# A change to a kernel

A Trainium2 kernel in raw Bass. Each change is traced through the code before it is run; then its result is given, and at the end why.

## The inputs

From the reference program:

~~~python
D_MODEL = 1024
BATCH = 1
SEQ = 1024
DEPTH = 1
N_MIXERS = 2
N_HGRN_LAYERS = (DEPTH + N_MIXERS - 1) // N_MIXERS
N_ATTN_LAYERS = (DEPTH - 1 + N_MIXERS - 1) // N_MIXERS
HGRN_HEAD_DIM = 128
HGRN_HEADS = D_MODEL // HGRN_HEAD_DIM
HGRN_CHUNK = 64
ATTN_HEADS = 16
ATTN_HEAD_DIM = D_MODEL // ATTN_HEADS
DILATED_GROUPS = ((128, 1), (512, 4), (2048, 16))
N_GROUPS = len(DILATED_GROUPS)
ATTN_BLOCK = 128
MLP_HIDDEN = 4 * D_MODEL
NORM_EPS = 1e-6
MIX_WIDTH = D_MODEL
CONV_WIDTH = MIX_WIDTH // 2
CONV_GROUPS = 8
CONV_K = 3
RET_WIDTH = MIX_WIDTH - CONV_WIDTH
RET_HEADS = 4
RET_HEAD_DIM = RET_WIDTH // RET_HEADS
RET_CHUNK = 128
ROPE_BASE = 10000.0
D_FF = 4 * D_MODEL
IN_COLS = 3 * CONV_WIDTH + 4 * RET_WIDTH
_drawn_inputs = setup_inputs
def setup_inputs(seed=0):
    out = dict(first_inputs(seed))
    for name, value in second_inputs(seed + 1).items():
        if name != "x":
            out[name + "_2"] = value
    return out
def setup_inputs(seed=0):
    import zlib
    import numpy as np
    out = dict(_drawn_inputs(seed))
    spreads = {}
    factors = {'hgrn_out_norm': 3.254, 'ret_norm_g_2': 3.215, 'norm_mlp': 2.721, 'conv_norm_g_2': 2.883}
    for name, (base, spread) in spreads.items():
        noise = np.random.default_rng([zlib.crc32(name.encode()), seed]).standard_normal(out[name].shape)
        drawn = base * np.exp(spread * noise) if base else spread * noise
        out[name] = __import__('jax').numpy.asarray(drawn.astype(out[name].dtype))
    for name, factor in factors.items():
        out[name] = (out[name] * factor).astype(out[name].dtype)
    return out
~~~

## The kernel

This version passes the check below. Parts that the changes do not touch are left out, as marked.

~~~python
from contextlib import ExitStack
import numpy as np
import concourse.bass as bass
from concourse import mybir
ALU = mybir.AluOpType
ACT = mybir.ActivationFunctionType
F32 = mybir.dt.float32
F32R = mybir.dt.float32r
U8 = mybir.dt.uint8
P = 128
D = 1024
S = 1024
# ... lines 13 to 21 left out
WINO_GROUPS = 6
# ... lines 23 to 33 left out
UP_PAIRS = FF // (2 * P)
MLP_PAIRS = UP_PAIRS + PAIRS * WINO_GROUPS
# ... lines 36 to 70 left out
    at = RET_ORDER.index(name)
# ... lines 72 to 92 left out
def at(g, step, first):
    return g * step + first
def build(nc, stream, x_t, gains, conv_w, lower_bound, head_rows, head_scalars, rope, ident_in, ones_in, masks_in, out_t):
    with ExitStack() as ctx:
        cursor = [(nc.sbuf_base + 63) // 64 * 64]
        def place(name, shape, dtype=F32, at=None):
            size = int(np.prod(shape[1:])) * (1 if dtype == U8 else 4)
            if at is None:
# ... lines 101 to 107 left out
        def sem(name):
            return ctx.enter_context(nc.semaphore(name))
        KB = 1024
# ... lines 111 to 115 left out
        w_raw = place("w_raw", [P, 2, KT, P])
# ... lines 117 to 135 left out
        ones = place("ones", [P, 3])
        gain = place("gain", [P, 9, KT])
        lb = place("lb", [P, 5, KT])
        cw = place("cw", [P, 3, CONV_TILES])
        tok_rms = place("tok_rms", [P, 2, NB, 2])
        G_MIX1, G_MLP1, G_MIX2, G_MLP2, G_FINAL, G_OUT1, G_OUT2, G_END1, G_END1_MIX2 = range(9)
        ho = place("hgrn_o", [P, KT, S], at=at_r1)
        a = at_r1 + 32 * KB
        h_v_t = [place(f"hgrn_v_t{b}", [P, S], at=a + b * 28 * KB) for b in range(2)]
        h_kq = [place(f"hgrn_kq{b}", [P, 2, S], at=a + 4 * KB + b * 12 * KB) for b in range(2)]
        h_k, h_q = [t[:, 0] for t in h_kq], [t[:, 1] for t in h_kq]
        h_s = [place(f"hgrn_scores{b}", [P, NB, BLK], at=a + 12 * KB + b * 12 * KB) for b in range(2)]
        a = at_x
        h_d = [place("hgrn_f", [P, S], at=a)]
        b = a + 4 * KB
        for n in range(1, LEVELS):
            h_d.append(place(f"hgrn_decay{2 ** n}", [P, S >> n], at=b))
            b += max((S >> n) * 4, 32)
        h_v = place("hgrn_v", [P, NB, P], at=a + 12 * KB)
        h_k_t = place("hgrn_k_t", [P, NB, P], at=a + 16 * KB)
        h_state = place("hgrn_state", [P, NB, P], at=a + 20 * KB)
        h_mix = place("hgrn_mixed", [P, NB // 2, BLK], at=a + 24 * KB)
        masks = place("masks", [P, 2, LEVELS - 1, BLK], U8, at=a + 28 * KB)
        op_hi = [place(f"wino{n}_hi", [P, 2, HALF], F32R, at=at_r1 + n * 8 * KB) for n in range(7)]
        op_lo = [place(f"wino{n}_lo", [P, 2, HALF], F32R, at=at_r1 + n * 8 * KB + 4 * KB) for n in range(7)]
        op_raw = [place(f"wino{n}", [P, 2, HALF], at=at_r1 + n * 8 * KB + 4 * KB) for n in range(7)]
        stage = place("stage", [P, 4, HALF], at=at_r1 + 56 * KB)
        stage_b11, stage_b12 = stage[:, 0:2], stage[:, 2:4]
        at_more = (at_inv, at_sum)
        more_hi = [place(f"w_more_hi{slot}", [P, 6, P], F32R, at=at_more[slot]) for slot in range(2)]
        s34_lo = [place(f"w_s34_lo{slot}", [P, 4, P], F32R, at=at_sig + slot * 2 * KB) for slot in range(2)]
        s12 = [place(f"w_s12_{slot}", [P, 4, P], at=at_w_lo + (slot * KT + 4) * P * 4) for slot in range(2)]
        s34 = [place(f"w_s34_{slot}", [P, 4, P], at=at_sig + slot * 2 * KB) for slot in range(2)]
        a22_lo = [place(f"w_a22_lo{slot}", [P, 2, P], F32R, at=at_more[slot] + 3 * KB) for slot in range(2)]
        at_xop = [at_r0 + n * KB for n in (0, 8, 32, 40, 64, 72, 80)]
        xop_hi = [place(f"xop{n}_hi", [P, 2, HALF], F32R, at=at_xop[n]) for n in range(7)]
        xop_lo = [place(f"xop{n}_lo", [P, 2, HALF], F32R, at=at_xop[n] + 4 * KB) for n in range(7)]
        xop_raw = [place(f"xop{n}", [P, 2, HALF], at=at_xop[n] + 4 * KB) for n in range(7)]
        x_sq = place("x_sq", [P, NH, HALF], at=at_xop[T4])
        x_raw = place("x_raw", [P, KT, S], at=at_r0 + 32 * KB)
        last_sq = place("last_sq", [P, HALF], at=at_sig + 2 * KB)
        plain_raw = place("plain_raw", [P, KT, S], at=at_r1 + 32 * KB)
        ro = place("ret_o", [P, HEADS2, S], at=at_r1)
        a = at_r1 + 16 * KB
        r_s = place("ret_scores", [P, NB, BLK], at=a)
        r_k_t = place("ret_k_t", [P, NB, P], at=a + 4 * KB)
        r_v = place("ret_v", [P, NB, P], at=a + 8 * KB)
        r_state = place("ret_state", [P, NB, P], at=a + 12 * KB)
        a = at_r1 + 32 * KB
        r_q = place("ret_q", [P, S], at=a)
        r_k = place("ret_k", [P, S], at=a + 4 * KB)
        r_cos = place("ret_cos", [P, S], at=a + 8 * KB)
        r_sin = place("ret_sin", [P, S], at=a + 12 * KB)
        r_qx = place("ret_q_xi", [P, S], at=a + 16 * KB)
        r_v_t = place("ret_v_t", [P, S], at=a + 20 * KB)
        r_c = place("ret_rows", [P, HEADS2, 2 * BLK], at=a + 24 * KB)
        r_rms = place("end1_inv_rms", [P, S], at=a + 28 * KB)
        r_c1 = place("ret_scalars", [P, HEADS2, 2])
        prod_ps = ctx.enter_context(nc.psum_tensor("prod_ps", [P, 4, HALF], F32))
        side_ps = ctx.enter_context(nc.psum_tensor("side_ps", [P, 2, S], F32))
        w_landed = [sem("w_landed0"), sem("w_landed1")]
        first_landed = [[sem(f"unit{u}_landed{part}") for part in range(3)] + [w_landed[u]] for u in range(2)]
        first_high = [sem("unit0_high"), sem("unit1_high")]
        first_split = [sem("unit0_split"), sem("unit1_split")]
        warm = sem("warm")
        half_spread = sem("half_spread")
        high_begun = sem("high_begun")
        high_made = sem("high_made")
        w_split = sem("w_split")
        tiles_used = sem("tiles_used")
        prod = sem("prod")
        evac = sem("evac")
        side_done = sem("side_done")
        side_taken = [sem("side_taken_even"), sem("side_taken_odd")]
        gains_in = sem("gains_in")
        params_in = sem("params_in")
        tables_in = sem("tables_in")
        ret_consts_in = sem("ret_consts_in")
        x_landed = [[sem(f"x{half}_landed{k}") for k in range(KT)] for half in range(NH)]
        x_again = [sem(f"x_again{k}") for k in range(KT)]
        w_sum = sem("w_sum")
        w_high = sem("w_high")
        w_parts = sem("w_parts")
        down_prod = sem("down_prod")
        down_taken = sem("down_taken")
        up_prod = sem("up_prod")
        up_copied = sem("up_copied")
        up_taken = sem("up_taken")
        h_made = sem("h_made")
        x_scaled = sem("x_scaled")
        x_sum = sem("x_sum")
        x_high = sem("x_high")
        h_sq = sem("h_sq")
        t_made = sem("t_made")
        s_high = sem("s_high")
        s_ready = sem("s_ready")
        u_ready = sem("u_ready")
        u_high = sem("u_high")
        sq_ready = sem("sq_ready")
        norm_sum = sem("norm_sum")
        var_ready = sem("var_ready")
        root_ready = sem("root_ready")
        sq_added = sem("sq_added")
        h_high = sem("h_high")
        h_ready = sem("h_ready")
        q_sig, gates, g_sig = sem("q_sig"), sem("gates"), sem("g_sig")
        qk_ready = sem("qk_ready")
        level_mixed = sem("level_mixed")
        level_fed = sem("level_fed")
        rms_paired = sem("rms_paired")
        rms_widened = sem("rms_widened")
        states_ready = sem("states_ready")
        o_kept = sem("o_kept")
        o_normed = sem("o_normed")
        o_squared = sem("o_squared")
        v_t_ready = sem("v_t_ready")
        y_full = sem("y_full")
        heads_back = sem("heads_back")
        final_tile = sem("final_tile")
        stored = sem("stored")
        lb_step = sem("lb_step")
        one_norm = tok_rms[:, 0, :, 0]
        banks = [prod_ps[:, n] for n in range(4)] + [side_ps[:, 0, 0:HALF], side_ps[:, 0, HALF:S]]
        inv_ps = side_ps[:, 1]
        near_banks = [banks[n] for n in (0, 1, 2, 3)]
        far_banks = [banks[n] for n in (4, 1, 5, 3)]
        bank_a, bank_b, bank_c = [banks[4], banks[2]], banks[5], banks[3]
        near_h = [stage[:, n] for n in range(4)]
        far_h = [op_raw[B21 + n // 2][:, n % 2] for n in range(4)]
        def plain_h(m):
            return [plain_raw[:, m + n % 2, (n // 2) * HALF:(n // 2 + 1) * HALF] for n in range(4)]
        def plain_pieces(m, last=False):
            order = [(m, 0), (m + 1, 1), (m, 1), (m + 1, 0)]
            return order[:2] + order[:1:-1] if last else order
        PLAIN_ORDER = [piece for m in range(0, KT, 2) for piece in plain_pieces(m, m == KT - 2)]
        H_ORDER = (B11, T1, T2, B21, B22, T3, T4)
        def square_home(m, half):
            if m < X_WINO:
                return x_sq[:, half]
            if m < KT - 1:
                return x_raw[:, m + 1, half * HALF:(half + 1) * HALF]
            return stage[:, 0] if half else last_sq[:]
        early_product = side_ps[:, 0, HALF:S]
        WARM_PRODUCTS = 2
        def half_chunks(half):
            return range(half * NB // 2, (half + 1) * NB // 2)
        LAST_ORDER = [(m, half) for m in range(KT - 2) for half in range(NH)]
        LAST_ORDER += [(m, half) for half in range(NH) for m in (KT - 2, KT - 1)]
        block = ctx.enter_context(nc.Block())
        @block.sync
        def _(sp):
            def load_unit(u, slot):
                sp.dma_start(w_raw[:, slot], stream[bass.ds(u, 1)].rearrange("u p k m -> (u p) k m")
                             ).then_inc(w_landed[slot], 16)
            def load_units(first, end):
                with sp.Fori(first // 2, end // 2) as i:
                    for slot in range(2):
                        sp.wait_ge(w_split, i * 2 + (slot - 1))
                        load_unit(i * 2 + slot, slot)
            def load_first(u, part):
                ks = slice(part * KT // 4, (part + 1) * KT // 4)
                sp.dma_start(w_raw[:, u, ks], stream[u, :, ks]).then_inc(first_landed[u][part], 16)
            def load_x(half, k):
                tok = slice(half * HALF, (half + 1) * HALF)
                sp.dma_start(x_in[:, k, tok], x_t[k, :, tok]).then_inc(x_landed[half][k], 16)
            for k in range(4):
                load_first(0, k)
                load_x(0, k)
            for k in range(4, KT):
                load_x(0, k)
                load_first(1, k - 4)
            for k in range(KT):
                load_x(1, k)
            sp.dma_start(ones[:], ones_in).then_inc(tables_in, 16)
            sp.dma_start(ident[:], ident_in).then_inc(tables_in, 16)
            sp.dma_start(masks_f32[:], masks_in).then_inc(tables_in, 16)
            load_units(2, U_OUT1)
            sp.wait_ge(side_done, hgrn_step(HEADS1 + 1, "back") + 1)
            for k in range(KT):
                u = U_OUT1 + k
                sp.wait_ge(w_split, u - 1)
                load_unit(u, u % 2)
                sp.dma_start(x_res[:, k], x_t[k]).then_inc(x_again[k], 16)
            load_units(U_OUT1 + KT, UNITS)
            for half in range(NH):
                for k in range(KT):
                    tok = slice(half * HALF, (half + 1) * HALF)
                    sp.wait_ge(final_tile, half * KT + k + 1)
                    sp.dma_start(out_t[k, :, tok], x_res[:, k, tok]).then_inc(stored, 16)
            sp.wait_ge(stored, 16 * NH * KT)
        @block.gpsimd
        def _(pool):
            def split_unit(u, slot):
                pool.wait_ge(w_landed[slot], (u - slot) * 8 + 16)
                if not (isinstance(u, int) and u < 2):
                    pool.wait_ge(prod, u * 2 - 2)
                pool.sem_inc(high_begun, 1)
                nc.gpsimd.tensor_copy(w_hi[:, slot], w_raw[:, slot]).then_inc(high_made, 1)
                pool.wait_ge(high_made, u + 1)
                for part in range(4):
                    ks = slice(part * KT // 4, (part + 1) * KT // 4)
                    low = nc.gpsimd.tensor_tensor(w_lo[:, slot, ks], w_raw[:, slot, ks],
                                                  w_hi[:, slot, ks].bitcast(F32), ALU.subtract)
                low.then_inc(w_split, 1)
            def split_after_late_start(u, slot, seen):
                pool.wait_ge(w_landed[slot], (u - slot) * 8 + 16)
                pool.wait_ge(tiles_used, seen)
                early, last = slice(0, KT - 1), slice(KT - 1, KT)
                nc.gpsimd.tensor_copy(w_hi[:, slot, early], w_raw[:, slot, early])
                pool.drain()
                nc.gpsimd.tensor_tensor(w_lo[:, slot, early], w_raw[:, slot, early],
                                        w_hi[:, slot, early].bitcast(F32), ALU.subtract)
                pool.wait_ge(prod, u * 2 - 2)
                nc.gpsimd.tensor_copy(w_hi[:, slot, last], w_raw[:, slot, last]).then_inc(high_made, 1)
                pool.drain()
                nc.gpsimd.tensor_tensor(w_lo[:, slot, last], w_raw[:, slot, last],
                                        w_hi[:, slot, last].bitcast(F32), ALU.subtract).then_inc(w_split, 1)
            def split_units(first, end):
# ... lines 354 to 360 stand in the diff
                    return nc.gpsimd.tensor_tensor(dst, src, high.bitcast(F32), ALU.subtract)
                for ks in (slice(0, 2), slice(2, 4)):
                    part = low(w_lo[:, slot, ks], w_raw[:, slot, ks], w_hi[:, slot, ks], 1)
# ... lines 364 to 378 stand in the diff
                        split_pair(at(g, 8, u0 + 6 + p), p % 2, at(g, 6, q + 3 + p))
                    up_pair(at(g, 8, u0 + 10), at(g, 6, q + 7))
                q = index * MLP_PAIRS
                up_pair(u0, q)
                up_pair(u0 + 2, q + 1)
                with pool.Fori(0, WINO_GROUPS - 1) as g:
                    group(g, q)
                group(WINO_GROUPS - 1, q)
                up_pair(u0 + MLP_PLAIN_DOWN - 4, q + MLP_PAIRS - 2)
                up_pair(u0 + MLP_PLAIN_DOWN - 2, q + MLP_PAIRS - 1)
            for u in range(2):
                for part in range(4):
                    ks = slice(part * KT // 4, (part + 1) * KT // 4)
                    pool.wait_ge(first_landed[u][part], 16)
                    high = nc.gpsimd.tensor_copy(w_hi[:, u, ks], w_raw[:, u, ks])
                    if part < 3:
                        high.then_inc(first_high[u], 1)
                        pool.wait_ge(first_high[u], part + 1)
                    else:
                        high.then_inc(high_made, 1)
                        pool.wait_ge(high_made, u + 1)
                    low = nc.gpsimd.tensor_tensor(w_lo[:, u, ks], w_raw[:, u, ks], w_hi[:, u, ks].bitcast(F32),
                                                  ALU.subtract)
                    low.then_inc(first_split[u] if part < 3 else w_split, 1)
            split_units(2, U_OUT1 + 2)
            split_after_late_start(U_OUT1 + 2, 0, 1)
            split_after_late_start(U_OUT1 + 3, 1, 2)
            split_units(U_OUT1 + 4, U_MLP1)
            split_mlp(U_MLP1, 0)
            split_units(U_MLP1 + MLP_PLAIN_DOWN, U_OUT2 + 2)
            split_after_late_start(U_OUT2 + 2, 0, 3)
            split_after_late_start(U_OUT2 + 3, 1, 4)
            split_units(U_OUT2 + 4, U_MLP2)
            split_mlp(U_MLP2, 1)
            split_units(U_MLP2 + MLP_PLAIN_DOWN, UNITS)
        @block.tensor
        def _(pe):
            def begin(u, slot, half):
                if half == 0:
                    pe.wait_ge(w_split, u + 1)
                if not (isinstance(u, int) and u < 2):
                    pe.wait_ge(evac, u * 2 + (half - 3))
            def tiles(slot, half, region, ks, count=None, into=None):
                into = prod_ps[:, 2 * slot + half] if into is None else into
                act = slice(half * HALF, (half + 1) * HALF)
                for k in ks:
                    if count is not None:
                        pe.wait_ge(*count(k, half))
                    w_h, w_l = w_hi[:, slot, k], w_lo[:, slot, k]
                    a_h, a_l = hi[region][:, k, act], lo[region][:, k, act]
                    nc.tensor.matmul(into, w_h, a_h, start=(k == 0), stop=False)
                    nc.tensor.matmul(into, w_h, a_l, start=False, stop=False)
                    last = nc.tensor.matmul(into, w_l, a_h, start=False, stop=(k == KT - 1))
                return last
            def product(u, slot, half, region, count=None, mid=None):
                begin(u, slot, half)
                tiles(slot, half, region, range(KT // 2), count)
                if mid is not None:
                    mid()
                tiles(slot, half, region, range(KT // 2, KT), count).then_inc(prod, 1)
            def by_tile_then_half(ready, before):
                return lambda k, half: (ready, before + (2 * k + half + 1))
            def late_start(u, region, count, after):
                for b in range(4):
                    begin(u + b // 2, b // 2, b % 2)
                    last = tiles(b // 2, b % 2, region, range(KT - 1), count)
                    if b % 2:
                        last.then_inc(tiles_used, 1)
                    for step in after[b]:
                        step()
                for b in range(4):
                    tiles(b // 2, b % 2, region, [KT - 1], count).then_inc(prod, 1)
            def units(u0, pairs, region, first=0):
                with pe.Fori(first, pairs) as j:
                    for slot in range(2):
                        for half in range(NH):
                            product(j * 2 + (u0 + slot), slot, half, region)
            def pair_free(step):
                if not (isinstance(step, int) and step < 2):
                    pe.wait_ge(side_taken[step_pair(step)], earlier_uses(step))
# ... lines 459 to 490 left out
            def spread(pair, which=0, wide=None, chunks=range(NB)):
                for c in chunks:
                    src = tok_rms[:, which, c, 0:1].to_broadcast([P, P]) if wide is None else wide[:, c]
# ... lines 494 to 512 left out
            def hgrn_iteration(n, par, mid_start=False):
# ... lines 514 to 577 left out
                for j, (uu, slot, half) in enumerate(slots):
# ... lines 579 to 581 left out
                    if ends[j] is not None:
# ... lines 583 to 588 left out
            def tiles_as_split(u, count):
                for k in range(KT):
                    if k % 2 == 0 and k < 6:
                        pe.wait_ge(first_split[u], k // 2 + 1)
                    elif k == 6:
                        pe.wait_ge(w_split, u + 1)
# ... lines 595 to 600 left out
            pe.wait_ge(w_split, 3)
# ... lines 602 to 618 left out
            def weight(slot, which, kk):
                if which <= S2:
                    return w_hi[:, slot, 2 * which + kk], w_lo[:, slot, 2 * which + kk]
                if which == A22:
                    return more_hi[slot][:, 4 + kk], a22_lo[slot][:, kk]
                at = 2 * (which - S3) + kk
                return more_hi[slot][:, at], s34_lo[slot][:, at]
# ... lines 626 to 635 left out
            def mlp(u0, index, before, h_before, t_norm, count, roots, left=0):
                first_group, first_up, first_pair = index * WINO_GROUPS, index * UP_PAIRS, index * MLP_PAIRS
# ... lines 638 to 651 left out
                def fourth(g, p):
                    u = u0 + 6 + p
                    pe.wait_ge(w_split, at(g, 8, u + 1))
                    pe.wait_ge(evac, at(g, 16, 2 * u + 2))
                    wino(bank_a[p % 2], p % 2, A22, h_op[T4], False).then_inc(down_prod, 1)
                def pairs(g):
                    for p in range(PAIRS):
                        slot = p % 2
                        if p:
                            first(g, p)
                        parts(g, 3 + p, 2)
                        if p:
                            free(g, p - 1, "P3")
                        else:
                            ready(g, T1)
                        wino(bank_b, slot, S1, h_op[T1], True).then_inc(down_prod, 1)
                        if p == 1:
                            ready(g, T4)
                        if p:
                            fourth(g, p - 1)
                        else:
                            ready(g, T2)
                        parts(g, 3 + p, 3)
                        free(g, p, "P1")
                        wino(bank_a[p % 2], slot, S2, h_op[T2], False).then_inc(down_prod, 1)
                        if p:
                            free(g, p - 1, "P2")
                        else:
                            ready(g, B21)
                        wino(bank_c, slot, A12, h_op[B21], True).then_inc(down_prod, 1)
                        parts(g, 3 + p, 4)
                        free(g, p, "P5")
                        if p == 0:
                            ready(g, B22)
                        wino(bank_b, slot, S4, h_op[B22], False).then_inc(down_prod, 1)
                        free(g, p, "P6")
                        if p == 0:
                            ready(g, T3)
                        wino(bank_a[p % 2], slot, S3, h_op[T3], False).then_inc(prod, 2)
                def upper(into, i, half, first, start, mid=None):
                    act = slice(half * HALF, (half + 1) * HALF)
                    for kk in range(KT - X_WINO):
                        k = X_WINO + kk
                        if start:
                            pe.wait_ge(u_ready, before + 2 * k + half + 1)
                        if kk == 2 and mid is not None:
                            mid()
                        w_h, w_l = w_hi[:, 1, 4 * i + kk], w_lo[:, 1, 4 * i + kk]
                        a_h, a_l = hi[0][:, k, act], lo[0][:, k, act]
                        more = not (first and kk == 0)
                        nc.tensor.matmul(into, w_h, a_h, start=not more, stop=False, skip_group_check=not first)
                        nc.tensor.matmul(into, w_h, a_l, start=False, stop=False, skip_group_check=not first)
                        mm = nc.tensor.matmul(into, w_l, a_h, start=False, stop=kk == KT - X_WINO - 1,
                                              skip_group_check=not first)
                    return mm
                def up_pair(g, r, q, u, into, start=False, behind_down=False, hooks=(None, None, None, None), last=False):
                    b_u, b_v, b_w, b_z = into
                    u += u0
                    after_p5, after_p3, after_p7, in_last = hooks
                    def copied(n):
                        pe.wait_ge(up_copied, at(g, 8, 4 * (first_up + r) + n))
                    parts(g, q, 1)
                    if start:
                        pe.wait_ge(u_ready, before + 2 * X_WINO)
                    pe.wait_ge(evac, at(g, 16, 2 * u - 2 if start else 2 * u - 4))
                    if behind_down:
                        free(g, PAIRS - 2, "P4")
                    wino(b_u, 0, A11, x_op[B11], True).then_inc(up_prod, 1)
                    parts(g, q, 2)
                    pe.wait_ge(evac, at(g, 16, 2 * u - 2))
                    wino(b_v, 0, S1, x_op[T1], True).then_inc(up_prod, 1)
                    if after_p5 is not None:
                        after_p5()
                    if start:
                        pe.wait_ge(evac, 2 * u - 1)
                    wino(b_w, 0, A12, x_op[B21], True)
                    parts(g, q, 3)
                    copied(1)
                    wino(b_u, 0, S2, x_op[T2], False).then_inc(up_prod, 1)
                    parts(g, q, 4)
                    copied(2)
                    wino(b_v, 0, S4, x_op[B22], False)
                    if after_p3 is not None:
                        after_p3()
                    pe.wait_ge(w_split, at(g, 8, u + 2))
                    upper(b_w, 0, 0, False, start).then_inc(up_prod, 1)
                    copied(3)
                    wino(b_u, 0, S3, x_op[T3], False).then_inc(up_prod, 1)
                    if after_p7 is not None:
                        after_p7()
                    if start:
                        pe.wait_ge(evac, 2 * u)
                    upper(b_z, 1, 1, True, start).then_inc(up_prod, 1)
                    pe.wait_ge(w_split, at(g, 8, u + 1))
                    pe.wait_ge(up_taken, at(g, 2, first_up + r + 1))
                    wino(b_u, 0, A22, x_op[T4], False).then_inc(prod, 2)
                    if last:
                        upper(b_u, 1, 0, False, start).then_inc(up_prod, 1)
                        upper(b_v, 0, 1, False, start, in_last).then_inc(prod, 2)
                    else:
                        upper(b_v, 0, 1, False, start).then_inc(up_prod, 1)
                        upper(b_u, 1, 0, False, start, in_last).then_inc(prod, 2)
                def group(g):
                    up_pair(g, 2, 2, 4, near_banks, hooks=(None, None, None, lambda: first(g, 0)))
                    pairs(g)
                    up_pair(g, 3, 7, 10, far_banks, behind_down=True,
                            hooks=(lambda: fourth(g, PAIRS - 1), None, None, None))
                up_pair(0, 0, 0, 0, near_banks, start=True,
                        hooks=(None, lambda: norm_sums(t_norm, count), lambda: norm_spread(t_norm + 1, roots), None))
                up_pair(0, 1, 1, 2, far_banks)
                with pe.Fori(0, WINO_GROUPS - 1) as g:
                    group(g)
                group(WINO_GROUPS - 1)
                up_pair(WINO_GROUPS, 2, 2, 4, near_banks)
                up_pair(WINO_GROUPS, 3, 3, 6, far_banks, last=True)
                u = u0 + MLP_PLAIN_DOWN
                def h_count(k, half):
                    return h_ready, h_before + PLAIN_ORDER.index((k, half)) + 1
                product(u, 0, 0, 1, h_count)
                pe.wait_ge(evac, 2 * u)
                product(u, 0, 1, 1, h_count)
                for half in range(NH):
                    product(u + 1, 1, half, 1)
                units(u, KT // 2 - left, 1, 1)
            mlp(U_MLP1, 0, 32, 0, T_NORM1, 2, HEADS1 + 2)
            def ret_old(n, name):
                pair = all_taken(ret_step(n, name))
                if name == "v":
                    pe.wait_ge(v_t_ready, n + 1)
                    turn(pair, r_v_t)
                elif name == "kv":
                    blocks_128(pair, lambda c: r_k_t[:, c], lambda c: r_v[:, c], NB - 1)
                elif name == "o":
                    pe.wait_ge(states_ready, n + (HEADS1 + 1))
                    outputs(pair, r_v, r_s, r_state, r_qx)
                else:
                    pe.wait_ge(o_normed, n + (HEADS1 + 1))
                    turn(pair, o_keep)
            def ret_new(n, name):
                first_k = isinstance(n, int) and n == 0 and name == "k"
                pair = (pair_free if first_k else all_taken)(ret_step(n, name))
                if name == "scores":
                    pe.wait_ge(qk_ready, n + (HEADS1 + 1))
                    blocks_128(pair, lambda c: r_k[:, c * BLK:(c + 1) * BLK],
                               lambda c: r_q[:, c * BLK:(c + 1) * BLK])
                else:
                    turn(pair, r_k)
            def both_sums(half):
                pe.wait_ge(norm_sum, 3 + half)
                for n, total in enumerate((flat_sum, flat_sum_g)):
                    if half == 0:
                        pair_free(T_NORM2 + n)
                    sums((T_NORM2 + n) % 2, total, chunks=half_chunks(half), finished=half == 1)
            def both_norms():
                pe.wait_ge(rms_paired, 1)
                norm_spread(T_NORM2 + 2, HEADS1 + 3, 1)
                spread((T_NORM2 + 3) % 2)
            def ret_iteration(n, par, first=False):
                u = n * 3 + U_IN2
                s0, s1 = par, 1 - par
                def old(name):
                    return None if first else lambda: ret_old(n - 1, name)
                count = by_tile_then_half(u_ready, 48) if first else None
                product(u, s0, 0, 0, count, mid=old("v"))
                if first:
                    both_sums(0)
                else:
                    ret_old(n - 1, "kv")
# ... lines 820 to 882 left out
        def _(dve):
# ... lines 884 to 903 left out
            def scaled(dst, u, slot, half, product=None):
                wait_prod(u, half)
                nc.vector.tensor_tensor(dst, bank(slot, half) if product is None else product, inv_rms[:, tokens(half)], ALU.mult
# ... lines 907 to 945 left out
            dve.sem_inc(norm_sum, 1)
# ... lines 947 to 950 left out
            dve.sem_inc(taken(T_NORM0 + 1), 1)
# ... lines 952 to 958 left out
            def gate_mul(o, gain_row, h, half, count):
                dve.wait_ge(g_sig, count)
                if o is ho:
# ... lines 962 to 985 left out
            def hgrn_iteration(n, par):
# ... lines 987 to 1062 left out
                if older:
# ... lines 1064 to 1073 left out
                    dve.sem_inc(states_ready, 1)
# ... lines 1075 to 1125 left out
            def advance(u0, make_operand, gain_row, high_before, sq_before, reload=False, with_gain=False):
# ... lines 1127 to 1150 left out
                if with_gain:
                    dve.drain()
                    dve.sem_inc(norm_sum, 1)
                finish(KT - 1, 1, with_gain)
                dve.drain()
                dve.sem_inc(norm_sum, 1)
            X_ORDER = (B11, T1, B21, B22, T2, T3, T4)
            def weight_sums(landed, slot_free, slot):
                dve.wait_ge(w_landed[slot], landed)
                dve.wait_ge(prod, slot_free)
                raw, made = w_raw[:, slot], s12[slot]
                nc.vector.tensor_tensor(made[:, 0:2], raw[:, 4:6], raw[:, 6:8], ALU.add)
                dve.drain()
                nc.vector.tensor_tensor(made[:, 2:4], made[:, 0:2], raw[:, 0:2], ALU.subtract
                                        ).then_inc(w_sum, 1)
            def more_weight_sums(slot):
                raw, made = w_raw[:, slot], s34[slot]
                nc.vector.tensor_tensor(made[:, 0:2], raw[:, 0:2], raw[:, 4:6], ALU.subtract)
                dve.drain()
                nc.vector.tensor_tensor(made[:, 2:4], raw[:, 2:4], s12[slot][:, 2:4], ALU.subtract
                                        ).then_inc(w_sum, 1)
            def advance_to_mlp(u0, index, gain_row, high_before, sq_before, reload=False):
# ... lines 1173 to 1182 left out
                def low(op):
                    dve.wait_ge(x_high, index * 7 + X_ORDER.index(op) + 1)
                    nc.vector.tensor_tensor(xop_lo[op][:], xop_raw[op][:], xop_hi[op][:].bitcast(F32), ALU.subtract
                                            ).then_inc(u_ready, 2 if op == T4 else 1)
                def first_sum():
# ... lines 1188 to 1190 left out
                    low(B11)
# ... lines 1192 to 1198 left out
                def lows(*ops):
                    for op in ops:
                        low(op)
# ... lines 1202 to 1220 left out
                dve.sem_inc(norm_sum, 1)
            advance_to_mlp(U_OUT1, 0, G_MLP1, 32, 16, reload=True)
            def mlp(u0, index, h_before, t_norm, finish):
                first_group, first_up = index * WINO_GROUPS, index * UP_PAIRS
                def relu(dst, src, half):
                    return nc.vector.scalar_tensor_tensor(dst, src, 0.0, inv_ps[:, tokens(half)], ALU.max, ALU.mult)
                def low(op, g):
                    dve.wait_ge(s_high, at(g, 7, 7 * first_group + H_ORDER.index(op) + 1))
                    src = stage_b11 if op == B11 else op_raw[op][:]
                    nc.vector.tensor_tensor(op_lo[op][:], src, op_hi[op][:].bitcast(F32), ALU.subtract
                                            ).then_inc(s_ready, 1)
# ... lines 1232 to 1239 left out
                def finish_up(g, r, u, b, h, before22=nothing, before12=nothing, before21=nothing, start=False,
# ... lines 1241 to 1244 left out
                    def wait_up(n):
                        dve.wait_ge(up_prod, at(g, 14, 7 * (first_up + r) + n))
# ... lines 1247 to 1250 left out
                    def end_c21():
                        dve.wait_ge(up_copied, at(g, 8, 4 * (first_up + r) + 4))
# ... lines 1253 to 1285 left out
                def near_phase(g):
                    far_squares = 4 * (first_up + 1)
# ... lines 1288 to 1295 left out
                    low(T2, g)
                    low(B21, g)
                    def before21():
                        low(T3, g)
                        take(g, 0, "P1", 0, 0, bank_a[0])
                    finish_up(g, 2, 4, near_banks, near_h, lambda: low(B22, g), lambda: all_sums(g, 6, 0), before21)
                def take_pairs(g):
                    for p in range(PAIRS):
# ... lines 1304 to 1310 left out
                        else:
                            low(T4, g)
# ... lines 1313 to 1325 left out
                def far_phase(g):
                    dve.wait_ge(h_sq, at(g, 8, 4 * first_up + 12))
                    combine(T1, stage_b12, stage_b11)
                    low(B11, g + 1)
                    low(T1, g + 1)
# ... lines 1331 to 1356 left out
                dve.sem_inc(taken(t_norm + 1), 1)
# ... lines 1358 to 1381 left out
            lower, upper = slice(0, P // 2), slice(P // 2, P)
# ... lines 1383 to 1386 left out
            def rotated(dst, u, slot, half):
# ... lines 1388 to 1390 left out
                nc.vector.tensor_tensor(sig[lower, half], bank(slot, half)[upper], r_sin[upper, tok], ALU.mult)
                nc.vector.tensor_tensor(sig[upper, half], bank(slot, half)[lower], r_sin[lower, tok],
# ... lines 1393 to 1401 left out
            def ret_states(n):
# ... lines 1403 to 1412 left out
                dve.sem_inc(states_ready, 1)
            def ret_out(n):
# ... lines 1415 to 1417 left out
                dve.sem_inc(o_kept, 1)
# ... lines 1419 to 1426 left out
            def ret_iteration(n, par, first=False):
# ... lines 1428 to 1444 left out
                dve.sem_inc(qk_ready, 1)
# ... lines 1446 to 1460 left out
                dve.sem_inc(v_t_ready, 1)
# ... lines 1462 to 1505 left out
            def conv_y(j):
# ... lines 1507 to 1510 left out
                dve.sem_inc(y_full, 2)
# ... lines 1512 to 1517 left out
            for j in range(CONV_TILES):
# ... lines 1519 to 1545 left out
                dve.sem_inc(o_kept, 1)
# ... lines 1547 to 1550 left out
            def last_advance(u0):
# ... lines 1552 to 1563 left out
                def half_summed():
                    dve.drain()
                    dve.sem_inc(norm_sum, 1)
# ... lines 1567 to 1588 left out
                dve.sem_inc(taken(T_NORM4 + 1), 1)
# ... lines 1590 to 1595 left out
        def _(act):
# ... lines 1597 to 1664 left out
            def take_back(n):
# ... lines 1666 to 1669 left out
                act.sem_inc(heads_back, 1)
# ... lines 1671 to 1773 left out
            def weight_highs(landed, slot_free, slot, sums_before, fourth=None):
                act.wait_ge(w_landed[slot], landed)
                act.wait_ge(prod, slot_free)
                nc.scalar.activation(w_hi[:, slot, 0:4], w_raw[:, slot, 0:4], ACT.Copy).then_inc(w_high, 1)
# ... lines 1778 to 1780 left out
                nc.scalar.activation(more_hi[slot][:, 0:4], s34[slot][:], ACT.Copy).then_inc(w_high, 1)
                if fourth is not None:
                    act.wait_ge(down_prod, fourth)
                nc.scalar.activation(more_hi[slot][:, 4:6], w_raw[:, slot, 6:8], ACT.Copy).then_inc(w_high, 1)
            def advance_to_mlp(u0, index, gain_row):
                def high(op):
                    nc.scalar.activation(xop_hi[op][:], xop_raw[op][:], ACT.Copy).then_inc(x_high, 1)
                def high_of(op, made):
                    act.wait_ge(x_sum, index * 4 + made)
# ... lines 1790 to 1794 left out
                for m in range(KT):
                    for half in range(NH):
# ... lines 1797 to 1808 left out
                        elif (m, half) == (3, 1):
# ... lines 1810 to 1815 left out
                            act.sem_inc(u_high, 2 * X_WINO)
# ... lines 1817 to 1820 left out
            def mlp(u0, index, count, finish):
                first_group, first_up, first_pair = index * WINO_GROUPS, index * UP_PAIRS, index * MLP_PAIRS
# ... lines 1823 to 1825 left out
                def high_of(op, g, made):
                    act.wait_ge(t_made, at(g, 4, 4 * first_group + made))
                    high(op)
                def copy(g, r, n, dst, src):
                    act.wait_ge(up_prod, at(g, 14, 7 * (first_up + r) + n))
                    nc.scalar.activation(dst, src, ACT.Copy).then_inc(up_copied, 1)
                def relu_copy(g, r, u, h, b, last=False):
                    if last:
                        act.wait_ge(up_prod, at(g, 14, 7 * (first_up + r) + 7))
# ... lines 1835 to 1840 left out
                def squares_early(g, r, h, then=None):
                    for n, at_h in enumerate((0, 3)):
                        act.wait_ge(h_made, at(g, 4, 2 * (first_up + r) + n + 1))
                        nc.scalar.activation(h[at_h], h[at_h], ACT.Square).then_inc(h_sq, 1)
                        if then is not None:
                            then(n)
                def squares_late(g, r, u, h, b, then=None, last=False):
                    for n, at_h in enumerate((1, 2) if last else (2, 1)):
# ... lines 1849 to 1852 left out
                        if then is not None:
                            then(2 + n)
                def highs(g, q, u, slot, fourth=None):
                    weight_highs(at(g, 64, (u0 + u - slot) * 8 + 16), at(g, 16, 2 * (u0 + u) - 2), slot,
                                 at(g, 12, 2 * (first_pair + q)),
                                 None if fourth is None else
# ... lines 1859 to 1902 left out
                def plain_phase(m, g, r, u, b, next_weights, last=False):
# ... lines 1904 to 1914 left out
                    if next_weights is not None:
# ... lines 1916 to 2065 left out
~~~

## The check

Each version is built for the chip and then run in the instruction-level simulator with its race detector on. The run must end, and the outputs must be finite and agree with the reference within bounds. A version can fail by a data race, a semaphore race, a deadlock, NaN or inf, wrong values, a read of memory that it has not written, or a refusal by the build. The simulator fills memory that was never written with NaN and refuses most reads of bytes that still belong to an earlier tile. The race detector takes semaphore waits and drains, with what follows from them, as order. Queue order serves between TensorE's matmuls and transposes, except in the row-tile case below; on another engine it does not order a compute instruction's write after an earlier compute instruction's read, whatever the distance. It also counts as data races, when nothing orders them, two engines on one PSUM bank and 32-partition quadrant, reads included; two matmuls from different row tiles of one tiling mode into one bank and quadrant; and two Pool instructions in which different Q7 cores both read or both write the same 16 partitions, the cores being counted from each operand's start partition. A wait on an engine's compute instruction covers its earlier compute instructions. Most reads of SBUF or PSUM bytes last written under another tensor's name are refused, padding included.

## Change 1, to the kernel above

~~~diff
--- before.py
+++ after.py
@@ -354,7 +354,7 @@
                 with pool.Fori(first // 2, end // 2) as i:
                     for slot in range(2):
                         split_unit(i * 2 + slot, slot)
-            def split_pair(u, slot, q):
+            def split_pair(u, slot, q, between=None, made=None):
                 pool.wait_ge(w_landed[slot], (u - slot) * 8 + 16)
                 def low(dst, src, high, highs):
                     pool.wait_ge(w_high, q * 4 + highs)
@@ -364,15 +364,20 @@
                 part.then_inc(w_parts, 1)
                 low(w_lo[:, slot, 4:6], s12[slot][:, 0:2], w_hi[:, slot, 4:6], 2).then_inc(w_parts, 1)
                 low(w_lo[:, slot, 6:8], s12[slot][:, 2:4], w_hi[:, slot, 6:8], 3).then_inc(w_parts, 1)
+                if between is not None:
+                    between()
                 for ks in (slice(0, 2), slice(2, 4)):
                     part = low(s34_lo[slot][:, ks], s34[slot][:, ks], more_hi[slot][:, ks], 3)
                 part.then_inc(w_parts, 1)
                 low(a22_lo[slot][:], w_raw[:, slot, 6:8], more_hi[slot][:, 4:6], 4).then_inc(w_split, 1)
-                pool.sem_inc(high_made, 1)
+                if between is None:
+                    pool.sem_inc(high_made, 1)
             def split_mlp(u0, index):
                 def up_pair(u, q):
-                    split_pair(u, 0, q)
-                    split_unit(u + 1, 1)
+                    def upper():
+                        pool.sem_inc(high_made, 1)
+                        split_unit(u + 1, 1)
+                    split_pair(u, 0, q, upper)
                 def group(g, q):
                     up_pair(at(g, 8, u0 + 4), at(g, 6, q + 2))
                     for p in range(PAIRS):
~~~

### Trace

**Step 1. The hunks.**
- Hunk 1 gives `split_pair` the parameters `between=None, made=None`. `made` is never used in the printed body.
- Hunk 2 calls `between()` after the first three of the lows that raise `w_parts`. The lows of `s34_lo` and `a22_lo` follow it. The tail `pool.sem_inc(high_made, 1)` now runs only without `between`.
- Hunk 2 also makes `up_pair` pass `upper`, which raises `high_made` and runs `split_unit(u + 1, 1)`. It touches `w_raw`, `w_hi`, `w_lo` of slot 1, and `high_begun`, `high_made`, `w_split`.
- `split_pair` calls in `group` pass no `between` and keep their old order.

**Step 2. Arity and trace-time names.** `split_pair(u, 0, q, upper)` binds `between=upper`. `upper` closes over `u`, an integer or a loop expression, and is called at once. Nothing is unbound.

**Step 3. `high_made`.** Take U as the even unit of a pair, with all units below U finished, so `high_made` is U. Old order: the tail increment gave U+1, and the copy of unit U+1 gave U+2. New order: `sem_inc` gives U+1, then the copy's `.then_inc(high_made, 1)` gives U+2. `pool.wait_ge(high_made, u + 1)` inside `split_unit(U+1)` asks for U+2, which needs the copy's completion. The low of slot 1 is therefore still ordered behind its high. Whether another engine waits on `high_made` at U+1 stands in left-out lines; no printed line outside Pool does so.

**Step 4. Can Pool block inside `between`?** `split_unit(U+1, 1)` waits for `w_landed[1]`. SP loads unit U+1 after `w_split` >= U, which the units below U give. It then waits `prod` >= 2(U+1)-2 = 2U, that is, every product of units below U, except, at a far pair, the last down pair's `fourth`.

Does PE need the fourth `w_parts` increment of U to get there? In `group`, `pairs(g)` raises `prod` by 2 for each pair before the far `up_pair` begins, and `up_pair` raises its 4 at its own end. The hook `first(g, 0)`, whose body is unseen, sits inside the near pair's last product and concerns the next pair, not U. The hook `fourth(g, PAIRS - 1)` waits `w_split` for a unit finished before the far pair. For the first pair, 2U is the end of the plain units. No cycle appears in the printed lines.

**Step 5. PE's waits on `w_parts` and `w_split`.** The `w_parts` increments stay in their order, first to fourth: the lows of `w_lo[0:4]`, `[4:6]`, `[6:8]`, then `s34_lo`. PE's `parts(g, q, 4)` still means `s34_lo` is made.

`w_split` is different: unit U+1 now contributes U+1 and `a22_lo` of unit U contributes U+2. PE first reads slot 1 in `upper(b_w, 0, 0, ...)` behind `pe.wait_ge(w_split, at(g, 8, u + 2))`, where both are in. Its later wait for `u + 1` before `A22` is weaker, but PE has already passed `u + 2`. PE is safe for both slots.

**Step 6. Slot 1 buffers.** The copy writes `w_hi[:, 1]`, last read by unit U-1's products, and `prod` >= 2U covers those. If U-1 was a down pair, its slot 1 A22 product is `fourth`, which reads `more_hi[1]` and `a22_lo[1]`, while `split_unit` writes only `w_hi` and `w_lo`. `s12[1]` shares bytes with `w_lo` slot 1, tiles 4 to 7, and was consumed by the previous slot 1 pair. This closes on the `prod` wait, since Pool's own lows of that pair precede PE's products.

**Step 7. The other reader of `w_split`: SP.** Does the swap change what the count promises there? The loads after `U_OUT1 + KT` run

`sp.wait_ge(w_split, i * 2 + (slot - 1))`
`load_unit(i * 2 + slot, slot)`

For unit U+2 in slot 0, i*2 is U+2, so the wait is for `w_split` >= U+1. In the old order the increment that reached U+1 was the one on

`low(a22_lo[slot][:], w_raw[:, slot, 6:8], more_hi[slot][:, 4:6], 4).then_inc(w_split, 1)`

the last Pool read of `w_raw[:, 0]` for unit U. That read itself waited for `w_high` of q*4 + 4, so ACT's last read was covered too.

In the new order, `w_split` reaches U+1 on the final low of `split_unit(U+1, 1)`, which has read only `w_raw[:, 1]`. SP may then start the DMA of unit U+2 over all of `w_raw[:, 0]`. Pool has yet to issue the `s34_lo` lows and the `a22_lo` low, which reads `w_raw[:, 0, 6:8]`.

**Step 8. Does anything else hold that DMA back?** SP's path has only the `w_split` wait, and no printed wait on `high_made`, `prod` or `w_high`. The `a22_lo` read comes after the increment in Pool's stream, so no edge leads from the read to the DMA. No edge runs the other way either: Pool's `w_landed[0]` wait for U+2 comes in the following split. The pair is unordered.

ACT has a second exposure. Its copies `more_hi[slot][:, 4:6]` from `w_raw[:, slot, 6:8]` were covered by the `w_high` wait of 4. Before `between`, Pool has waited only for 3, so ACT's fourth high is unordered as well. The third high reads `s34`, whose sums DVE has finished by the w_high-3 wait if the left-out wait before it says so; that part is not needed.

**Step 9. Trips.** The first up pair has U = `U_MLP1`. SP loads unit U+2 in the same Fori on `w_split` >= U+1, so the fault appears at the first up pair. Near pair (U = u0+4): unit u0+6 is loaded on u0+5, same. Far pair (u0+10): unit u0+12 on u0+11, same. The tail pairs are alike. The load of U+3 into slot 1 waits U+2 and is sound.

**Step 10. How large is the window?** Two `s34_lo` lows precede the `a22_lo` low on Pool. The Trainium skill's DMA page puts roughly 2 µs of fixed cost on a transfer, most of it completion, so bytes might or might not change before the read. Values may go wrong, but the missing order does not depend on that timing.

**Step 11. Weighing.** No deadlock, semaphore fault or illegal operand was found. All `w_split` increments come from Pool's compute instructions, so its count is unambiguous; only its meaning at U+1 moved. The forecast is a data race on `w_raw[:, 0, 6:8]` between SP's load of unit U+2 and Pool's `a22_lo` read (and ACT's fourth high), first met in the first MLP pair. Wrong values rank behind it as a possible consequence.

Verdict before the run: it fails with a data race (chance of passing: 4 in 100).

### Result

The version failed with a data race.

~~~text
RaceCondition: Single-core race (core 0)
WRITE(w_raw_55) without proper synchronization with prior op READ(w_raw_55) which is Activation instruction #319, but this WRITE is only synchronized with Activation instructions through #318. The current op is SDMA packets on HWDGE queue of SP (qSPDynamicHW) engines 0,1,2,3,4,5,6,7,8,9,10,11,12,13,14,15 (#75 on engine 0).
Prior Instruction I-13391 : ACT Activation out=[dt.float32r@w_more_hi0_117_set+512:[[768, 128], [1, 256]]] in=[dt.float32@w_raw_55_set+768:[[2048, 128], [1, 256]], 0, 1, 0] func=ActivationFunctionType.Copy  update:S[w_high]++1
Current Instruction I-260 :  SP DMACopy out=[dt.float32@w_raw_55_set:[[2048, 128], [1, 1024]], R64[SP_bcreg0_lo:SP_bcreg0_hi]] in=[dt.float32@stream_set:R[SP_tmp_258][[1024, 128], [1, 1024]], R64[SP_bcreg0_lo:SP_bcreg0_hi]] queue=qSPDynamicHW mode=Copy oob_is_err=True cce_op=AluOpType.bypass single_packet=False ant_dge_precooked=True  update:S[w_landed0]+=16
~~~

## Trying a fix

Steps 7 and 8 found this. READ is ACT #319, the fourth high copying `w_raw` tiles 6:8 of slot 0 into `more_hi[0]`. WRITE is SP's next DMA into that slot. SP is ordered only through ACT #318, matching Pool's `w_high` wait of 3. The `a22_lo` low must raise `w_split` before `between()`.

~~~diff
--- before.py
+++ after.py
@@ -366,10 +366,11 @@
                 low(w_lo[:, slot, 6:8], s12[slot][:, 2:4], w_hi[:, slot, 6:8], 3).then_inc(w_parts, 1)
                 if between is not None:
+                    low(a22_lo[slot][:], w_raw[:, slot, 6:8], more_hi[slot][:, 4:6], 4).then_inc(w_split, 1)
                     between()
                 for ks in (slice(0, 2), slice(2, 4)):
                     part = low(s34_lo[slot][:, ks], s34[slot][:, ks], more_hi[slot][:, ks], 3)
                 part.then_inc(w_parts, 1)
-                low(a22_lo[slot][:], w_raw[:, slot, 6:8], more_hi[slot][:, 4:6], 4).then_inc(w_split, 1)
                 if between is None:
+                    low(a22_lo[slot][:], w_raw[:, slot, 6:8], more_hi[slot][:, 4:6], 4).then_inc(w_split, 1)
                     pool.sem_inc(high_made, 1)
             def split_mlp(u0, index):
~~~

`w_split` at U+1 again follows the fourth high and Pool's last read of slot 0, so SP's load is ordered. The upper unit still precedes the `s34_lo` lows, which read no `w_raw`; `parts(g, q, 4)` guards them on PE. All counts keep their totals. The early wait for `w_high` of 4 follows the first three `w_parts` increments, so no cycle appears. A left-out reader that takes `w_split` as covering `s34_lo` remains the main risk. Chance of passing: 87 in 100.

The patched version passed the check.

The run confirms that the patched order passes the check, and says nothing of a chip, where it was not run. The patch cures the fault. SP's wait of U+1 again stands behind the `a22_lo` low, at every `up_pair` call alike. It gives up part of the change: the upper unit now waits for `w_high` of q*4 + 4 and the `a22_lo` low, and overtakes only the two `s34_lo` lows. The feared left-out reader of `w_split` raised no fault.

## Why change 1 failed

The deciding rule comes from the code: where one count is all that a refill waits for, it must imply that every earlier compute instruction that reads the buffer is done, on every engine, unless other waits or drains order that reader. In the original kernel, `w_split` reached U+1 only on the `a22_lo` low, whose own wait also put ACT's fourth high behind that count.

A chip is exposed too. The Trainium skill's overview calls unsynchronised concurrent access to one memory a real hazard, and Pool's `a22_lo` read even follows the increment. Whether values would change is not run.

The trace in hindsight. Step 7 decided it, and step 8 added ACT's fourth high, the read that the message names. Step 11 put Pool's `a22_lo` read first. That pair appears in no message, though the failing code leaves it open, and the patched version orders it by placing the `a22_lo` low and its `w_split` increment before `between()`. Steps 3 and 4 leaned on left-out lines: other waits on `high_made`, and the body of `first`. The result leaves step 10's window unmeasured.

To carry over. When work that raises a shared progress count is moved ahead of the remaining reads of a buffer, check every waiter on that count, the DMA that refills the buffer included, for what the value used to imply about all its readers on every engine.
